# A change to a kernel

A Trainium2 kernel in raw Bass for eight cores. Each change is traced through the code before it is run; then its result is given, and at the end why.

## The inputs

From the reference program:

~~~python
D_MODEL = 1024
BATCH = 8
SEQ = 2048
DEPTH = 2
DEC_BATCH = 128
DEC_SEQ = 8
PAST_LEN = 16384
N_EVEN = (DEPTH + 1) // 2
N_ODD = DEPTH // 2
W_A = D_MODEL // 2
W_B = D_MODEL // 2
W_C = D_MODEL
CONV_A_WIDTH = 3
CONV_B_WIDTH = 31
POOL_WINDOWS = (2, 4, 8, 16)
N_POOL_GROUPS = len(POOL_WINDOWS)
POOL_GROUP = W_C // N_POOL_GROUPS
POOL_BUF = max(POOL_WINDOWS) - 1
PLE_DIM = 256
EVEN_SPLITS = (W_A, W_A, W_A, W_A, W_B, W_B, W_B)
IN_EVEN = sum(EVEN_SPLITS)
IN_ODD = 2 * W_C
EPS = 1e-6
def setup_inputs(seed: int = 0) -> dict:
    key = jax.random.key(seed)
    ks = jax.random.split(key, 24)
    f = jnp.float32
    n = lambda k, s, sc=1.0: (jax.random.normal(k, s, f) * sc).astype(f)
    return {
        "x_prompt": n(ks[0], (BATCH, SEQ, D_MODEL)),
        "x_sample": n(ks[1], (DEC_BATCH, DEC_SEQ, D_MODEL)),
        "state_conv_a": n(ks[2], (N_EVEN, DEC_BATCH, CONV_A_WIDTH - 1, W_A)),
        "state_conv_b": n(ks[3], (N_EVEN, DEC_BATCH, CONV_B_WIDTH - 1, W_B)),
        "state_pool": n(ks[4], (N_ODD, DEC_BATCH, POOL_BUF, W_C)),
        "p_prompt": n(ks[5], (DEPTH, BATCH, SEQ, PLE_DIM)),
        "p_sample": n(ks[6], (DEPTH, DEC_BATCH, DEC_SEQ, PLE_DIM)),
        "norm_g": 1.0 + n(ks[7], (DEPTH, D_MODEL), 0.02),
        "w_in_even": n(ks[8], (N_EVEN, D_MODEL, IN_EVEN), D_MODEL ** -0.5),
        "conv_a_w": n(ks[9], (N_EVEN, CONV_A_WIDTH, W_A), CONV_A_WIDTH ** -0.5),
        "conv_b_w": n(ks[10], (N_EVEN, CONV_B_WIDTH, W_B), CONV_B_WIDTH ** -0.5),
        "conv_b_bias": n(ks[11], (N_EVEN, W_B), 0.02),
        "ln_b_gamma": 1.0 + n(ks[12], (N_EVEN, W_B), 0.02),
        "ln_b_beta": n(ks[13], (N_EVEN, W_B), 0.02),
        "w_out_even": n(ks[14], (N_EVEN, W_A + W_B, D_MODEL), (W_A + W_B) ** -0.5),
        "w_in_odd": n(ks[15], (N_ODD, D_MODEL, IN_ODD), D_MODEL ** -0.5),
        "pool_map": n(ks[16], (N_ODD, N_POOL_GROUPS, POOL_GROUP, POOL_GROUP), POOL_GROUP ** -0.5),
        "pool_scale": 1.0 + n(ks[17], (N_ODD, W_C), 0.1),
        "w_out_odd": n(ks[18], (N_ODD, W_C, D_MODEL), W_C ** -0.5),
        "ple_proj": n(ks[19], (DEPTH, PLE_DIM, D_MODEL), PLE_DIM ** -0.5),
        "ple_gate": n(ks[20], (DEPTH, D_MODEL, D_MODEL), D_MODEL ** -0.5),
        "final_norm_g": 1.0 + n(ks[21], (D_MODEL,), 0.02),
    }
~~~

## The kernel

This version passes the check below. Parts that the changes do not touch are left out, as marked.

~~~python
import contextlib
import numpy as np
import concourse.bass as bass
import concourse.mybir as mybir
from concourse.bass_utils import run_bass_kernel_spmd
F32, BF16 = mybir.dt.float32, mybir.dt.bfloat16
ALU = mybir.AluOpType
AF = mybir.ActivationFunctionType
EPS = 1e-6
NCORES = 8
NSLOT = 4
GW = 612
# ... lines 13 to 17 left out
CHUNKS = dict(PIECES)
OFFS = dict(zip([n for n, _ in PIECES], np.cumsum([0] + [128 * 256 * k for _, k in PIECES]).tolist()))
WTOTAL = sum(128 * 256 * k for _, k in PIECES)
class Unit:
    def __init__(self, kind, ti, npt):
        self.kind, self.ti = kind, ti
        self.S = kind == "S"
        self.T = 128 if self.S else 512
        self.first = not self.S and ti == 0
        self.last = self.S or ti == npt - 1
        self.odd = not self.S and ti % 2 == 1
        self.phase = 1 if self.S else ti // 2
    def v(self, ap):
        return ap.rearrange("p (s t) -> p s t", t=8) if self.S else ap
    def tap(self, ext, c, H, k):
        if not self.S:
            return ext[:, c, k:k + 512]
        L = H + 8
        return ext[:, c, 0:16 * L].rearrange("p (s l) -> p s l", l=L)[:, :, k:k + 8]
    def new(self, ext, c, H):
        return self.tap(ext, c, H, H)
def groups_of(it, un):
    st = it[0]
# ... lines 41 to 43 left out
def master_plan(NPT):
    S = NPT
    P = [("P0", 0, 0)]
    def norm(u, i):
        return [("NR", u, (i, c)) for c in range(8)]
    def ys(u, *js):
        return [("Y", u, j) for j in js]
    def A(u, j):
        return [("A", u, j), ("AD", u, j)]
    def seq(text, **unit):
        out = []
        for word in text.split():
# ... lines 56 to 61 stand in the diff
        more = not s
# ... lines 63 to 119 stand in the diff
    if st == "X":
        return [("sqx", (u, i))]
    if st == "N":
# ... lines 123 to 146 left out
def dve_events(it, un):
    st, u, i = it
# ... lines 149 to 156 left out
    if st == "F":
        return ([] if un.S or u == 0 else [("gh", (u, i))]) + [("glu", (u, i))] + ([("gl32", (u, i))] if un.last else [])
    if st == "C":
        return [("xbb", (u, i))]
    if st == "ST":
        return [("m2", u), ("var", u)]
    if st == "Y":
        return [("xc", (u, i)), ("xn", (u, i))] + ([("yb", (u, i - 1))] if i else []) + ([("yb", (u, 3))] if i == 3 else [])
    if st == "A":
        return ([] if un.S else [("ch", (u, i))]) + [("cx", (u, i))] + ([] if un.S else [("cs", (u, i))])
    if st == "AD":
        return [(k, (u, i)) for k in ("a1", "a2", "a3", "ya")] + ([("nas", 0)] if un.S and i == 3 else [])
    if st == "O":
        return [("hO", (u, *i))]
    if st == "G":
# ... lines 172 to 180 stand in the diff
    if st == "UH":
        return [("uh", (u, i))]
    return []
def build(NPT):
    S = NPT
    nc = bass.Bass("TRN2", target_bir_lowering=False)
    def din(name, shape):
        return nc.dram_tensor(name, list(shape), F32, kind="ExternalInput").ap()
    def dout(name, shape):
        return nc.dram_tensor(name, list(shape), F32, kind="ExternalOutput").ap()
# ... lines 191 to 195 left out
    cst = din("cst", [128, 96])
    wts = din("wts", [WTOTAL])
    y_p = dout("y_p", [NPT, 128, 8, 512]); y_s = dout("y_s", [128, 8, 128])
# ... lines 199 to 205 stand in the diff
    ring = [sb(f"ring{i}", [128, 10 * 256], BF16) for i in range(NSLOT)]
    big = [sb(f"big{i}", [128, 8, 528]) for i in range(3)]
    hbf2 = [sb(f"hbf{i}", [128, 8, 512], BF16) for i in range(2)]
# ... lines 209 to 214 left out
    hu = sb("hu", [128, 8, 15])
    X4 = [sb(f"X4_{i}", [128, 4 * GW], BF16) for i in range(2)]
    W4 = sb("W4", [128, 16, 8, 32], BF16)
# ... lines 218 to 224 stand in the diff
    sdt = sb("sdt", [128, 512])
    cst_sb = sb("cst_sb", [128, 96])
    pa = sb("pa", [128, 4, 37]); pb = sb("pb", [128, 8, 4])
# ... lines 228 to 244 left out
    cnt_t = cst_sb[:, 0:64]
# ... lines 246 to 273 left out
    B = [bufs_of(u) for u in range(NPT + 1)]
# ... lines 275 to 284 left out
        st, u, i = it
# ... lines 286 to 295 left out
        if st in ("U", "Z"):
# ... lines 297 to 299 left out
        if st in ("O", "G"):
            return two(f"{st}{i[0]}", i[1])
        return []
    first_group = {}
    ng = 0
    for it in plan:
        first_group[it] = ng
        ng += groups_of(it, units[it[1]])
    table = {}
    def count(kind, key, by=1):
        table.setdefault(kind, {})
        table[kind][key] = by * (len(table[kind]) + 1)
    for it in plan:
        for kind, key in act_events(it, units[it[1]]):
            count(kind, key)
        for kind, key in dve_events(it, units[it[1]]):
# ... lines 316 to 323 left out
    for it in plan:
# ... lines 325 to 334 left out
    et_no, et_reader, c_no, c_item = {}, [], {}, []
    a_no, a_key, z_no, z_key, y_no, y_key = {}, [], {}, [], {}, []
    for it in plan:
        st, u, i = it
# ... lines 339 to 345 left out
        elif st == "C":
            c_no[(u, i)] = len(c_item); c_item.append(it)
        elif st == "A":
# ... lines 349 to 355 stand in the diff
        if st == "P0":
            sp_plan += [("x", 0, 0), ("PB",), ("x", 0, 1), ("cst",), ("w4",), ("x", 1, 0), ("x", 1, 1), ("PA",)]
        for n, use in enumerate(first_use):
# ... lines 359 to 366 left out
            sp_plan += [("x", S, 0), ("sta",)]
        if st == "G" and u != S and i[1] == 7:
            if i[0] == 0:
# ... lines 370 to 388 stand in the diff
            sp_plan.append(("na_s",))
        if it in (("Y", S, 3), ("PL", S, 0)):
            sp_plan.append(("stp", 0 if st == "Y" else 1))
# ... lines 392 to 397 left out
    def dma_kind(d):
        if d[0] == "w":
            return f"ring{d[1] % NSLOT}", 1
        if d[0] in ("x", "y"):
# ... lines 402 to 414 stand in the diff
            table.setdefault(kind, {})
            table[kind][d] = max(table[kind].values(), default=0) + 16 * by
            dma_sem[d] = kind
    sm = {kind: es.enter_context(nc.semaphore(f"s_{kind}")) for kind in table}
    class Waits:
        def __init__(self, e):
            self.e, self.seen = e, {}
        def wait_ge(self, kind, *key):
            v = at(kind, *key)
            if self.seen.get(kind, 0) < v:
                self.seen[kind] = v
                self.e.wait_ge(sm[kind], v)
        def landed(self, *d):
            kind = dma_sem[d]
            v = table[kind][d]
            if self.seen.get(kind, 0) < v:
                self.seen[kind] = v
                self.e.wait_ge(sm[kind], v)
    def conv_row(u):
        return GW if u == S else 544
# ... lines 435 to 439 left out
    for it in plan:
        st, u, i = it
        un = units[u]
# ... lines 443 to 478 left out
    def pe_program(pe):
        w = Waits(pe)
        def fresh(g):
            if g >= 8:
                kind, key = bank_free[g - 8]
                w.wait_ge(kind, *(key if isinstance(key, tuple) else (key,)))
            return bank(g)
        for it in plan:
# ... lines 487 to 492 left out
            if st == "N":
                bk = fresh(g)
                w.wait_ge("setup", 1)
                for c in range(8):
# ... lines 497 to 500 left out
                    src = b.sqx if i == 0 else b.sq
                    ins = pe.matmul(bk[:, 0:T], lhsT=onesb[:], rhs=src[:, c, 0:T], start=(c == 0), stop=(c == 7))
                ins.then_inc(sm["mm"], 1)
            elif st == "F":
# ... lines 505 to 508 left out
                cols = [(wv[0], 0), (wv[0], 128), (wv[1], zc)]
# ... lines 510 to 609 left out
            elif st in ("U", "Z"):
                bk = fresh(g)
                for c in (range(4) if un.S else (i % 2,)):
# ... lines 613 to 615 left out
                    for k in range(8):
                        w.wait_ge("nrm", u, 1, k)
                        ins = pe.matmul(out, lhsT=wv[c // 2][:, k, c0:c0 + 128], rhs=b.hbf[:, k, 0:T], start=(k == 0), stop=(k == 7))
                ins.then_inc(sm["mm"], 1)
            elif st == "M":
                bk = fresh(g)
                for c in (range(i * 4, i * 4 + 4) if un.S else (i,)):
                    grp, hh = c // 2, c % 2
                    wt = wv[grp % 2 if un.S else 0]
# ... lines 625 to 633 stand in the diff
    def act_program(act):
        w = Waits(act)
# ... lines 636 to 642 left out
        def et_free(it):
            n = et_no[it]
            if n >= 2:
                kind, key = et_reader[n - 2]
                w.wait_ge(kind, *key)
            return et[n % 2]
        def h_copy(u, l, c):
            b, un = B[u], units[u]
            w.wait_ge("hO", u, l, c)
            lo, hi = (c * 4, c * 4 + 4) if un.S else (c, c + 1)
            act.activation(out=b.hbf[:, lo:hi, 0:un.T], in_=b.hT[:, lo:hi, 0:un.T], func=AF.Copy).then_inc(sm["hbO"], 1)
        def square_gate(u, l, c):
            b, un = B[u], units[u]
            w.wait_ge("hG", u, l, c)
            lo, hi = (c * 4, c * 4 + 4) if un.S else (c, c + 1)
            act.activation(out=b.sq[:, lo:hi, 0:un.T], in_=b.hT[:, lo:hi, 0:un.T], func=AF.Square).then_inc(sm["sqG"], 1)
        tables("natural_log_exp_and_others")
        for it in plan:
# ... lines 661 to 686 left out
            elif st == "F":
# ... lines 688 to 695 left out
                if un.last and i == 3:
                    w.wait_ge("gl32", u, 3)
                    act.activation(out=b.gl32, in_=b.gl32, func=AF.Copy, scale=0.5).then_inc(sm["nb"], 1)
            elif st == "C":
                w.wait_ge("mm", g)
                if u == 2:
                    w.landed("y", 0, 0)
# ... lines 703 to 709 stand in the diff
                w.wait_ge("mm", last_group(it))
                if u in (2, 3):
                    w.wait_ge("nrm", u - 2, 2, 7)
# ... lines 713 to 752 left out
            elif st == "U4":
                for c in range(4):
                    w.wait_ge("mm", g + c)
                    act.activation(out=un.new(b.ue, c, 15), in_=bank(g + c)[:, 0:T], func=AF.Copy).then_inc(sm["ue"], 1)
            elif st == "U" and un.S:
                w.wait_ge("mm", g)
                w.landed("stp", i)
                dst = b.ue[:].rearrange("p c (s l) -> p c s l", l=23)[:, :, :, 15:23]
                act.activation(out=dst, in_=bank(g)[:].rearrange("p (c s t) -> p c s t", s=16, t=8), func=AF.Copy).then_inc(sm["ue"], 1)
                act.activation(out=npn[:, i * 4:i * 4 + 4, :].rearrange("p c t -> p (c t)"), in_=bank(g)[:], func=AF.Copy).then_inc(sm["npn"], 1)
# ... lines 763 to 776 stand in the diff
                n = z_no[(u, i)]
                if n >= 8:
                    w.wait_ge("ym", *z_key[n - 8])
                act.activation(out=zst[n % 8], in_=bank(g)[:], func=AF.Silu).then_inc(sm["zs"], 1)
    def dve_program(dve):
        w = Waits(dve)
        def y_b(u, j):
            T = units[u].T
            b = B[u]
            w.wait_ge("sy", u, j)
            w.wait_ge("szb", u, j)
            dve.tensor_tensor(out=b.ycat[:, 4 + j, 0:T], in0=et[et_no[("Y", u, j)] % 2][:, 0:T], in1=b.szb[:, j, 0:T], op=ALU.mult).then_inc(sm["yb"], 1)
        def h_add(u, l, c, bk):
            b, un = B[u], units[u]
            lo, hi = (c * 4, c * 4 + 4) if un.S else (c, c + 1)
            h = b.hT[:, lo:hi, 0:un.T].rearrange("p c t -> p (c t)")
            dve.tensor_tensor(out=h, in0=bk[:], in1=h, op=ALU.add).then_inc(sm["hO"], 1)
        for it in plan:
            st, u, i = it
            un, b = units[u], B[u]
            T = un.T
            g = first_group[it]
            L = 16 * 23 if un.S else 15 + 512
            if st == "P0":
                dve.memset(onesb[:], 1.0).then_inc(sm["setup"], 1)
                dve.memset(c512[:], 1.0 / 512.0).then_inc(sm["setup"], 1)
                for p in range(2):
                    dve.memset(glu2[p][:, :, 0:30], 0.0)
# ... lines 805 to 807 left out
                dve.memset(glus[:, :, 608:GW], 0.0).then_inc(sm["setup"], 1)
# ... lines 809 to 817 left out
            elif st == "NR":
# ... lines 819 to 826 left out
                if n == 0 and u in (2, 3):
                    w.wait_ge("mm", last_group(("G", u - 2, (1, 7))))
                dst = (b.hT if n == 2 else b.hbf)[:, c, 0:T]
                rr = b.lnm if n == 2 else b.rr
                dve.scalar_tensor_tensor(out=dst, in0=b.hT[:, c, 0:T], scalar=gv(c, n), in1=rr[:, 0:T], op0=ALU.mult, op1=ALU.mult).then_inc(sm["nrm"], 1)
# ... lines 832 to 843 stand in the diff
                dve.scalar_tensor_tensor(out=un.new(b.glu, i, 30), in0=un.v(e[:, 0:T]), scalar=1.0, in1=un.v(bank(g)[:, 0:T]),
                                         op0=ALU.add, op1=ALU.mult).then_inc(sm["glu"], 1)
                if un.last:
                    n = 128 if un.S else 32
                    dve.scalar_tensor_tensor(out=b.gl32[:, i, 0:n], in0=e[:, T - n:T], scalar=1.0, in1=bank(g)[:, T - n:T],
                                             op0=ALU.add, op1=ALU.mult).then_inc(sm["gl32"], 1)
            elif st == "SB":
                w.landed("stb")
                dst = glus[:, :, 0:608].rearrange("p j (s l) -> p j s l", l=38)[:, :, :, 0:30]
# ... lines 853 to 863 left out
            elif st == "Y":
                n = y_no[it]
                if n:
                    w.wait_ge("xn", *y_key[n - 1])
                w.wait_ge("var", u)
                dve.tensor_tensor(out=dt_[0][:, 0:T], in0=b.xb[:, i, 0:T], in1=b.lnm[:, 0:T], op=ALU.subtract).then_inc(sm["xc"], 1)
                w.wait_ge("rs", u)
                w.wait_ge("xc", u, i)
                if n >= 2:
                    w.wait_ge("sy", *y_key[n - 2])
                dve.tensor_tensor(out=xnt[n % 2][:, 0:T], in0=dt_[0][:, 0:T], in1=b.lnr[:, 0:T], op=ALU.mult).then_inc(sm["xn"], 1)
                if i:
                    y_b(u, i - 1)
                if i == 3:
                    y_b(u, 3)
            elif st == "A":
                n = a_no[(u, i)]
                if un.S:
                    w.landed("sta")
                else:
# ... lines 884 to 886 left out
                w.wait_ge("sza", u, i) if un.S else w.wait_ge("mm", g + 1)
# ... lines 888 to 892 left out
            elif st == "AD":
                n = a_no[(u, i)]
                ga = first_group[("A", u, i)]
# ... lines 896 to 899 left out
                dve.scalar_tensor_tensor(out=un.v(dt_[2][:, 0:T]), in0=un.tap(b.cxe, cj, 2, 1), scalar=cawv(i, 1), in1=un.v(qt[n % 2][:, 0:T]),
                                         op0=ALU.mult, op1=ALU.add).then_inc(sm["a1"], 1)
                w.wait_ge("a1", u, i)
                dve.scalar_tensor_tensor(out=un.v(dt_[3][:, 0:T]), in0=un.tap(b.cxe, cj, 2, 2), scalar=cawv(i, 2), in1=un.v(dt_[2][:, 0:T]),
                                         op0=ALU.mult, op1=ALU.add).then_inc(sm["a2"], 1)
                w.wait_ge("a2", u, i)
                w.wait_ge("mm", last_group(("A", u, i)) if un.S else ga + 2)
                dve.tensor_tensor(out=dt_[1][:, 0:T], in0=pg, in1=dt_[3][:, 0:T], op=ALU.mult).then_inc(sm["a3"], 1)
                w.wait_ge("a3", u, i)
                w.wait_ge("sza", u, i)
                dve.tensor_tensor(out=b.ycat[:, i, 0:T], in0=dt_[1][:, 0:T], in1=qt[2 + n % 2][:, 0:T], op=ALU.mult).then_inc(sm["ya"], 1)
                if un.S and i == 3:
                    dve.tensor_copy(out=nas, in_=b.cxe[:].rearrange("p j (s l) -> p j s l", l=10)[:, :, :, 8:10]).then_inc(sm["nas"], 1)
            elif st == "O":
                w.wait_ge("mm", g)
                h_add(u, *i, bank(g))
            elif st == "G":
                l, oc = i
                w.wait_ge("gth", u, l, oc)
                w.wait_ge("mm", g + 1)
                d = dt_[et_no[it] % 2]
                dve.scalar_tensor_tensor(out=d[:, 0:512], in0=et[et_no[it] % 2][:], scalar=1.0, in1=bank(g + 1)[:], op0=ALU.add, op1=ALU.mult).then_inc(sm["gt"], 1)
                w.wait_ge("gt", u, l, oc)
                w.wait_ge("hbO", u, l, oc)
                lo, hi = (oc * 4, oc * 4 + 4) if un.S else (oc, oc + 1)
# ... lines 925 to 956 stand in the diff
                z = zst[z_no[(u, i)] % 8]
                for c in (range(i * 4, i * 4 + 4) if un.S else (i,)):
                    o = (c % 4) * 128 if un.S else 0
                    dve.scalar_tensor_tensor(out=b.ycat[:, c, 0:T], in0=bank(g)[:, o:o + T], scalar=pscv(c), in1=z[:, o:o + T], op0=ALU.mult, op1=ALU.mult).then_inc(sm["ym"], 1)
# ... lines 961 to 965 left out
                    dve.tensor_copy(out=b.ue[:, :, 0:15], in_=hu[:, h:h + 4, :]).then_inc(sm["uh"], 1)
                elif i % 2 == 0:
                    w.wait_ge("ue", u - 1, h + 3)
                    dve.tensor_copy(out=b.ue[:, :, 0:15], in_=B[u - 1].ue[:, :, 512:527]).then_inc(sm["uh"], 1)
                else:
                    w.wait_ge("ue", u, h + 3)
                    dve.tensor_copy(out=hu[:, h:h + 4, :], in_=b.ue[:, :, 512:527]).then_inc(sm["uh"], 1)
    def issue(e, w, d):
        sem = sm[dma_sem[d]]
# ... lines 975 to 980 left out
        elif d[0] == "w4":
            e.dma_start(out=w4h[:], in_=w4).then_inc(sem, 16)
        elif d[0] == "sta":
            e.dma_start(out=cxes[:], in_=sta).then_inc(sem, 16)
        elif d[0] == "stb":
            w.wait_ge("mm", last_group(("ST", 0, 0)))
            e.dma_start(out=stage, in_=stb).then_inc(sem, 16)
        elif d[0] == "stp":
# ... lines 989 to 995 stand in the diff
            name = loads[n][1]
            size = 256 * CHUNKS[name]
            if n >= NSLOT:
                w.wait_ge("mm", wlast[n - NSLOT])
            if n in (0, 1):
                w.landed("x", 0, n)
            src = wts[OFFS[name]:OFFS[name] + 128 * size].rearrange("(p n) -> p n", p=128)
            e.dma_start(out=ring[n % NSLOT][:, 0:size], in_=src).then_inc(sem, 16)
        elif d[0] == "x":
            u, h = d[1], d[2]
            if u == S:
# ... lines 1007 to 1016 stand in the diff
            if u == S:
# ... lines 1018 to 1025 stand in the diff
                e.dma_start(out=pTs[:], in_=psm).then_inc(sem, 16)
            else:
                if l:
                    w.wait_ge("mm", last_group(("G", u, (0, 7))))
# ... lines 1030 to 1054 stand in the diff
        elif d[0] == "nb_new":
            w.wait_ge("nb", S)
            e.dma_start(out=nb_new, in_=gl32s[:]).then_inc(sem, 16)
        elif d[0] == "np_new":
            w.wait_ge("npn", 1)
            e.dma_start(out=np_new, in_=npn).then_inc(sem, 16)
# ... lines 1061 to 1069 left out
        elif d[0] == "old":
            e.dma_start(out=nb_old, in_=stb_rows[:, 8:30, :]).then_inc(sem, 16)
            e.dma_start(out=np_old, in_=stp_rows[:, 8:15, :]).then_inc(sem, 16)
# ... lines 1073 to 1075 left out
            issue(pool, w, d)
    def sp_program(sp):
        w = Waits(sp)
# ... lines 1079 to 1085 stand in the diff
    def _(e):
        pe_program(e)
    @block.scalar
    def _(e):
        act_program(e)
    @block.vector
    def _(e):
        dve_program(e)
    @block.gpsimd
    def _(e):
        pool_program(e)
    @block.sync
    def _(e):
# ... lines 1099 to 1106 left out
    return c
def chunked(a):
# ... lines 1109 to 1114 stand in the diff
    for j in range(4):
        views[f"Fa{j}"] = ie[:, 4:6, j, SHUFFLE].reshape(1024, 256)
        views[f"Aa{j}"] = ie[:, 1:3, j].reshape(1024, 256)
        views[f"Ab{j}"] = ie[:, 0:4:3, j].reshape(1024, 256)
    for h in range(2):
# ... lines 1120 to 1130 stand in the diff
                w_in_odd, pool_map, pool_scale, w_out_odd, ple_proj, ple_gate, final_norm_g):
# ... lines 1132 to 1138 stand in the diff
    def ext(st, new, width):
        s, r, ft = st.shape
        out = np.zeros((128, ft // 128, width), np.float32)
        e = np.zeros((128, ft // 128, s, r + new), np.float32)
        e[:, :, :, 0:r] = st.reshape(s, r, ft // 128, 128).transpose(3, 2, 0, 1)
        out[:, :, 0:s * (r + new)] = e.reshape(128, ft // 128, s * (r + new))
        return out
    return {
        "xp": f(x_prompt[i].reshape(NPT, 512, 8, 128).transpose(0, 3, 2, 1)),
        "xs": f(x_sample[s0:s0 + 16].reshape(128, 8, 128).transpose(2, 1, 0)),
# ... lines 1149 to 1155 stand in the diff
    }
_NC_CACHE = {}
def kernel(**inputs):
    inputs = {k: np.asarray(v) for k, v in inputs.items()}
    NPT = inputs["x_prompt"].shape[1] // 512
    if NPT not in _NC_CACHE:
# ... lines 1162 to 1166 left out
    R = res.results
    def rows(a, per):
        c = a.shape[1]
        return a.reshape(128, c, -1, per).transpose(2, 3, 1, 0).reshape(-1, per, c * 128)
    y_prompt = np.stack([R[i]["y_p"].transpose(0, 3, 2, 1).reshape(NPT * 512, 1024) for i in range(NCORES)], 0)
# ... lines 1172 to 1180 stand in the diff
~~~

## The check

Each version is built for the chip and then run in the instruction-level simulator with its race detector on. The run must end, and the outputs must be finite and agree with the reference within bounds. A version can fail by a data race, a semaphore race, a deadlock, NaN or inf, wrong values, a read of memory that it has not written, or a refusal by the build. The simulator fills memory that was never written with NaN and refuses most reads of bytes that still belong to an earlier tile. The race detector takes semaphore waits and drains, with what follows from them, as order. Queue order serves between TensorE's matmuls and transposes, except in the row-tile case below; on another engine it does not order a compute instruction's write after an earlier compute instruction's read, whatever the distance. It also counts as data races, when nothing orders them, two engines on one PSUM bank and 32-partition quadrant, reads included; two matmuls from different row tiles of one tiling mode into one bank and quadrant; and two Pool instructions in which different Q7 cores both read or both write the same 16 partitions, the cores being counted from each operand's start partition. A wait on an engine's compute instruction covers its earlier compute instructions. Most reads of SBUF or PSUM bytes last written under another tensor's name are refused, padding included.

## Change 1, to the kernel above

~~~diff
--- before.py
+++ after.py
@@ -56,6 +56,15 @@
             st, u, j = word[:-2], unit[word[-2]], int(word[-1])
             out += A(u, j) if st == "A" else [(st, u, j)]
         return out
+    def weave(*lists):
+        out = []
+        for n, it in enumerate(lists[0]):
+            out.append(it)
+            for other in lists[1:]:
+                out += other[n:n + 1]
+        for other in lists[1:]:
+            out += other[len(lists[0]):]
+        return out
     for t in range(NPT // 2):
         a, b = 2 * t, 2 * t + 1
         s = t == NPT // 2 - 1
@@ -63,57 +72,52 @@
         if t == 0:
             q = lambda text: seq(text, a=a, b=b)
             P += [("X", a, n) for n in range(4)] + [("N", a, 0)] + norm(a, 0)
-            P += q("Fa0") + [("W4", 0, 0)] + [("X", b, n) for n in range(4)] + q("Fa1 XCa0") + [("N", b, 0)] + norm(b, 0)
-            P += q("Fb0 XCa1 Fb1 Aa0 Ca0 XCb0 Ab0 Ca1 XCb1 Fa2 Cb0 Fb2 Cb1 XCa2 Fa3 XCb2 Fb3 Ca2 XCa3 Aa1 Cb2 XCb3 Ab1 Ca3 Aa2 Cb3")
-            P += [("ST", a, 0), ("ST", b, 0)] + q("Ab2") + ys(a, 0) + q("Aa3") + ys(a, 1, 2) + q("Ab3") + ys(a, 3) + ys(b, 0, 1, 2, 3)
+            P += q("Fa0 XCa0") + [("W4", 0, 0)] + [("X", b, n) for n in range(4)] + q("Fa1 XCa1") + [("N", b, 0)] + norm(b, 0)
+            P += q("Fb0 Ca0 XCb0 Fb1 Ca1 XCb1 Fa2 Cb0 XCa2 Fb2 Cb1 XCb2 Fa3 Ca2 XCa3 Fb3 Cb2 XCb3 Aa0 Ca3 Ab0 Cb3")
+            P += [("ST", a, 0), ("ST", b, 0)] + q("Aa1") + ys(a, 0) + q("Ab1") + ys(a, 1) + q("Aa2") + ys(a, 2) + q("Ab2") + ys(a, 3)
+            P += q("Aa3") + ys(b, 0, 1) + q("Ab3") + ys(b, 2, 3)
         else:
             q = lambda text: seq(text, a=a, b=b, S=S)
-            P += q("Fa0") + [("N", a - 1, 2)] + norm(a - 2, 2) + q("FS0 Fa1") + norm(a - 1, 2)
-            P += q("XCa0 FS1 XCS0 Aa0 Ca0 XCa1 AS0 CS0 XCS1") + [("XL", b, 0)] + q("Fa2 Ca1 FS2 CS1 Fa3 XCa2 FS3 XCS2")
-            P += [("X", b, n) for n in range(4)] + q("Aa1") + [("N", b, 0)] + q("Ca2") + norm(b, 0) + q("XCa3 AS1 CS2 XCS3")
-            P += q("Fb0 Ca3 Fb1 XCb0 CS3 XCb1") + [("ST", a, 0), ("ST", S, 0)] + q("Ab0 Cb0") + ys(a, 0, 1) + q("Aa2") + ys(a, 2, 3)
-            P += q("AS2 Cb1") + ys(S, 0, 1) + q("Ab2") + ys(S, 2, 3) + q("Fb2 Fb3 XCb2 XCb3 Ab1 Aa3 Cb2 AS3 Cb3") + [("ST", b, 0)]
-            P += q("Ab3") + ys(b, 0, 1, 2, 3)
-        group = (a, S, b) if s else (a, b)
-        def block(st, l, h):
-            out = []
-            for u in group:
-                out += [(st, u, (l, h))] if u == S else [(st, u, (l, c)) for c in range(4 * h, 4 * h + 4)]
-            return out
-        P += block("O", 0, 0) + block("O", 0, 1) + ([("SB", S, 0)] if more else []) + block("G", 0, 0)
-        g = block("G", 0, 1)
-        P += g[:-2] + [("N", a, 1)] + g[-2:] + ([("N", S, 1)] if s else [])
-        P += [("UH", a, 0)] + norm(a, 1) + (norm(S, 1) if s else [])
-        P += [("U4", a, 0), ("N", b, 1)] + norm(b, 1) + [("Z", a, c) for c in range(4)]
-        P += [("UH", b, 0)] + [("PL", a, c) for c in range(4)]
+            na, nb = norm(a - 2, 2), norm(a - 1, 2)
+            P += na[:4] + q("Fa0 XCa0") + [("YS", a - 2, 0), ("N", a - 1, 2)] + na[4:] + q("FS0 XCS0") + [("YS", a - 2, 1)]
+            P += q("Fa1") + nb[:4] + q("FS1 Ca0") + [("YS", a - 1, 0)] + q("XCa1 Fa2") + nb[4:] + q("CS0 XCS1 FS2 Ca1 XCa2") + [("YS", a - 1, 1)]
+            P += q("Fa3 CS1 XCS2 FS3 Ca2 XCa3 CS2 XCS3 Aa0") + [("XL", b, 0)] + q("Ca3 AS0 CS3") + [("ST", a, 0), ("ST", S, 0)]
+            P += q("Aa1") + ys(a, 0, 1) + q("AS1") + [("X", b, n) for n in range(4)] + [("N", b, 0)] + norm(b, 0) + ys(S, 0, 1)
+            P += q("Fb0 XCb0 Fb1 XCb1 Aa2") + ys(a, 2, 3) + q("AS2 Cb0") + ys(S, 2, 3) + q("Ab2 Cb1 Fb2 XCb2 Fb3 XCb3 Ab0 Cb2 Ab1 Cb3")
+            P += [("ST", b, 0)] + q("Aa3") + ys(b, 0) + q("AS3") + ys(b, 1) + q("Ab3") + ys(b, 2, 3)
+        def block(st, l):
+            one = lambda u: [(st, u, (l, c)) for c in range(2 if u == S else 8)]
+            return one(a) + (one(S) if s else []), one(b)
+        oa, ob = block("O", 0)
+        ga, gb = block("G", 0)
+        P += oa + ob + ([("SB", S, 0)] if more else []) + ga
+        P += gb[:2] + [("N", a, 1)] + ([("N", S, 1)] if s else []) + weave(gb[2:], norm(a, 1), norm(S, 1) if s else [])
+        P += [("UH", a, 0), ("U4", a, 0), ("N", b, 1)] + norm(b, 1) + [("Z", a, c) for c in range(4)]
+        P += [("UH", b, 0), ("PL", a, 0), ("PL", a, 1)]
         if s:
             P += [("U", S, 0), ("Z", S, 0)]
         P += [("U4", b, 0)] + [("M", a, c) for c in range(4)]
         P += [("PL", S, 0)] if s else []
-        P += [("Z", b, c) for c in range(4)] + [("UH", b, 1)] + [("PL", b, c) for c in range(4)]
+        P += [("Z", b, c) for c in range(4)] + [("UH", b, 1), ("PL", b, 0), ("PL", b, 1)]
         P += [("M", S, 0)] if s else []
         P += [("UH", a, 1)] + [("U", a, c) for c in range(4, 8)]
         P += [("M", b, c) for c in range(4)]
         P += [("U", S, 1)] if s else []
-        P += [("UH", b, 2)] + [("PL", a, c) for c in range(4, 8)]
+        P += [("UH", b, 2), ("PL", a, 2), ("PL", a, 3)]
         P += [("U", b, c) for c in range(4, 8)] + [("Z", a, c) for c in range(4, 8)]
         P += [("Z", S, 1), ("PL", S, 1)] if s else []
-        P += [("UH", b, 3)] + [("PL", b, c) for c in range(4, 8)]
+        P += [("UH", b, 3), ("PL", b, 2), ("PL", b, 3)]
         P += [("M", a, c) for c in range(4, 8)]
         P += [("M", S, 1)] if s else []
-        o = block("O", 1, 0) + block("O", 1, 1)
-        P += [("Z", b, c) for c in range(4, 8)] + o[:4] + [("M", b, c) for c in range(4, 8)]
-        o = o[4:]
+        oa, ob = block("O", 1)
+        ga, gb = block("G", 1)
+        P += [("Z", b, c) for c in range(4, 8)] + oa[:4] + [("M", b, c) for c in range(4, 8)] + oa[4:]
         if more:
-            o[4:4] = [("X", a + 2, n) for n in range(2)]
-            o += [("X", a + 2, n) for n in range(2, 4)] + [("X", S, n) for n in range(2)] + [("N", a + 2, 0), ("N", S, 0)]
-        P += o + block("G", 1, 0)
-        g = block("G", 1, 1)
-        if more:
-            nr = norm(a + 2, 0)
-            P += g[:4] + g[4:5] + nr[0:2] + g[5:6] + nr[2:4] + [("N", a, 2)] + g[6:7] + nr[4:6] + g[7:8] + nr[6:8] + norm(S, 0)
+            x = [("X", a + 2, n) for n in range(4)]
+            P += ob[:4] + x[:2] + ob[4:] + x[2:] + [("X", S, n) for n in range(2)] + [("N", a + 2, 0), ("N", S, 0)] + ga
+            P += weave(gb[:4], norm(a + 2, 0)) + [("N", a, 2)] + gb[4:] + norm(S, 0)
         else:
-            P += g[:-2] + [("N", a, 2), ("N", S, 2)] + g[-2:] + norm(a, 2) + norm(S, 2) + [("N", b, 2)] + norm(b, 2)
+            P += ob + ga + gb[:2] + [("N", a, 2), ("N", S, 2)] + weave(gb[2:], norm(a, 2), norm(S, 2)) + [("N", b, 2)] + norm(b, 2)
     return P
 def act_events(it, un):
     st, u, i = it
@@ -172,9 +176,9 @@
         return [("gt", (u, *i)), ("hG", (u, *i))]
     if st == "PL":
         out = []
-        for c in (range(i * 4, i * 4 + 4) if un.S else (i,)):
-            out += [("pl", (u, c, k)) for k in range(c // 2 + 1)] + [("yp", (u, c))]
-            out += [("fx", (u, c, 0)), ("fx", (u, c, 1))] if un.first else []
+        for p in (range(i * 2, i * 2 + 2) if un.S else (i,)):
+            out += [("pl", (u, p, k)) for k in range(4 - p)] + ([("yh", (u, p))] if un.S else []) + [("yp", (u, p))]
+            out += [("fx", (u, p, 0)), ("fx", (u, p, 1))] if un.first else []
         return out
     if st == "M":
         return [("ym", (u, c)) for c in (range(i * 4, i * 4 + 4) if un.S else (i,))]
@@ -199,7 +203,6 @@
     na_p = dout("na_p", [128, 4, 2]); nb_p = dout("nb_p", [128, 4, 32]); np_p = dout("np_p", [128, 8, 15])
     na_s = dout("na_s", [128, 4, 16, 2]); nb_new = dout("nb_new", [128, 4, 128]); np_new = dout("np_new", [128, 8, 128])
     nb_old = dout("nb_old", [16, 22, 512]); np_old = dout("np_old", [16, 7, 1024])
-    gscr = nc.dram_tensor("gscr", [NPT + 1, 4, 128 * GW], BF16).ap()
     es = contextlib.ExitStack()
     def sb(name, shape, dt=F32):
         return es.enter_context(nc.sbuf_tensor(name, list(shape), dt))
@@ -218,7 +221,9 @@
     w4h = sb("w4h", [128, 16, 8])
     lnm2 = [sb(f"lnm{i}", [128, 512]) for i in range(2)]
     rr2 = [sb(f"rr{i}", [128, 512]) for i in range(2)]
-    dt_ = [sb(f"dt{i}", [128, 528]) for i in range(4)]
+    dts = sb("dts", [128, 4, 528])
+    dt_ = [dts[:, i, :] for i in range(4)]
+    dt2 = [dts[:, 0:2, :], dts[:, 2:4, :]]
     et = [sb(f"et{i}", [128, 512]) for i in range(2)]
     qt = [sb(f"qt{i}", [128, 512]) for i in range(4)]
     xnt = [sb(f"xnt{i}", [128, 512]) for i in range(2)]
@@ -349,7 +354,7 @@
             a_no[(u, i)] = len(a_key); a_key.append((u, i))
         elif st == "Z":
             z_no[(u, i)] = len(z_key); z_key.append((u, i * 4 + 3) if u == S else (u, i))
-    sp_plan, pool_plan = [], []
+    sp_plan, pool_plan, act_plan = [], [], []
     issued = 0
     for it in plan:
         st, u, i = it
@@ -370,19 +375,21 @@
                 pool_plan.append(("p", u, 1))
             elif u + 2 < S:
                 pool_plan.append(("p", u + 2, 0))
-        if st == "F":
-            sp_plan.append(("g", u, i))
         if st == "XC":
             sp_plan.append(("x4", u, i))
         if it == ("O", 0, (1, 0)):
             sp_plan += [("x", 2, 0), ("x", 2, 1)]
         if st == "XL":
-            sp_plan += [("x", u, 0), ("x", u, 1)]
+            act_plan += [("x", u, 0), ("x", u, 1)]
+        if st == "YS":
+            act_plan.append(("y", u, i))
         if st == "NR" and i[0] == 2:
             if u == S:
                 sp_plan += [("y", S, 0)] if i[1] == 7 else []
-            elif i[1] in (3, 7):
+            elif u == 2 and i[1] in (3, 7):
                 sp_plan.append(("y", u, i[1] // 4))
+            elif u == 3 and i[1] % 2:
+                sp_plan.append(("y", u, i[1] // 2))
         if it == ("F", S, 3):
             sp_plan.append(("nb_new",))
         if it == ("AD", S, 3):
@@ -402,13 +409,13 @@
             return (f"{d[0]}{d[1] % 2}{d[2]}" if d[1] != S else f"{d[0]}S"), 1
         if d[0] == "p":
             return "pS" if d[1] == S else f"p{d[1] % 2}", 1
-        if d[0] in ("g", "x4"):
-            return f"{d[0]}_{c_no[(d[1], d[2])] % (4 if d[0] == 'g' else 2)}", 1
+        if d[0] == "x4":
+            return f"x4_{c_no[(d[1], d[2])] % 2}", 4
         if d[0] == "old":
             return "old", 2
         return d[0], 1
     dma_sem = {}
-    for q, queue in (("sp", sp_plan), ("pool", pool_plan)):
+    for q, queue in (("sp", sp_plan), ("pool", pool_plan), ("act", act_plan)):
         for d in queue:
             kind, by = dma_kind(d)
             kind = f"{kind}_{q}"
@@ -625,9 +632,11 @@
                     out = bk[:, (c % 4) * 128:(c % 4) * 128 + 128] if un.S else bk[:, 0:T]
                     for k2 in range(2):
                         if un.first:
-                            w.wait_ge("fx", u, 2 * grp + k2, 1)
+                            w.wait_ge("fx", u, grp, 1)
                         else:
-                            w.wait_ge("yp", u, 2 * grp + k2)
+                            if un.S:
+                                w.wait_ge("yh", u, grp)
+                            w.wait_ge("yp", u, grp)
                         ins = pe.matmul(out, lhsT=wt[:, 8 + k2, hh * 128:(hh + 1) * 128], rhs=b.ycat[:, 2 * grp + k2, 0:T],
                                         start=(k2 == 0), stop=(k2 == 1))
                 ins.then_inc(sm["mm"], 1)
@@ -703,7 +712,7 @@
                     w.landed("y", 0, 1)
                 act.activation(out=b.xb[:, i, 0:T], in_=bank(g)[:, 0:T], func=AF.Identity, bias=biasv(i)).then_inc(sm["xb"], 1)
                 if u in (1, 3, S):
-                    w.landed("g", u if un.S else u - 1, i)
+                    w.landed("x4", u if un.S else u - 1, i)
                 act.activation(out=b.sqc[:, i, 0:T], in_=bank(g)[:, 0:T], func=AF.Square, bias=biasv(i)).then_inc(sm["sqb"], 1)
             elif st == "ST":
                 tables("natural_log_exp_and_others")
@@ -763,14 +772,19 @@
             elif st == "U":
                 w.wait_ge("mm", g)
                 if un.first:
-                    w.wait_ge("fx", u, i - 4, 1)
+                    w.wait_ge("fx", u, (i - 4) // 2, 1)
                 else:
-                    w.wait_ge("yp", u, i - 4)
+                    w.wait_ge("yp", u, (i - 4) // 2)
                 if un.odd:
                     w.wait_ge("uh", u, 1)
                 else:
                     w.wait_ge("uh", u + 1, 0)
                 act.activation(out=un.new(b.ue, i % 4, 15), in_=bank(g)[:, 0:T], func=AF.Copy).then_inc(sm["ue"], 1)
+            elif st == "YS":
+                issue(act, w, ("y", u, i))
+            elif st == "XL":
+                issue(act, w, ("x", u, 0))
+                issue(act, w, ("x", u, 1))
             elif st == "Z":
                 tables("silu_and_others")
                 w.wait_ge("mm", g)
@@ -832,12 +846,12 @@
             elif st == "F":
                 if not un.S and u:
                     if u >= 2:
-                        w.landed("g", u - 2, i)
+                        w.landed("x4", u - 2, i)
                         w.wait_ge("mm", last_group(("ST", 1, 0)))
                     w.wait_ge("glu", u - 1, i)
                     dve.tensor_copy(out=b.glu[:, i, 0:30], in_=B[u - 1].glu[:, i, 512:542]).then_inc(sm["gh"], 1)
                     if u >= 2 and not un.odd:
-                        w.landed("g", u - 2, i)
+                        w.landed("x4", u - 2, i)
                 w.wait_ge("th", u, i)
                 w.wait_ge("szb", u, i) if un.S else w.wait_ge("mm", g)
                 e = et[et_no[it] % 2]
@@ -925,32 +939,42 @@
                 h = b.hT[:, lo:hi, 0:T].rearrange("p c t -> p (c t)")
                 dve.scalar_tensor_tensor(out=h, in0=d[:, 0:512], scalar=0.5, in1=h, op0=ALU.mult, op1=ALU.add).then_inc(sm["hG"], 1)
             elif st == "PL":
-                for c in (range(i * 4, i * 4 + 4) if un.S else (i,)):
-                    grp = c // 2
-                    win = 2 << grp
-                    w.wait_ge("ue", u, i if un.S else c)
+                for p in (range(i * 2, i * 2 + 2) if un.S else (i,)):
+                    win = 16 >> p
+                    c = (2 * p) % 4
+                    w.wait_ge("ue", u, i if un.S else 2 * p + 1)
                     if not un.S:
-                        w.wait_ge("uh", u, (2 if un.odd else 1) if c >= 4 else 0)
-                    cur, lo = b.ue[:, c % 4, :], 0
-                    for lvl in range(grp + 1):
+                        w.wait_ge("uh", u, (2 if un.odd else 1) if p >= 2 else 0)
+                    ue = b.ue[:, c:c + 2, :]
+                    cur, lo = ue, 0
+                    for lvl in range(4 - p):
                         sh = 1 << lvl
                         if lvl:
-                            w.wait_ge("pl", u, c, lvl - 1)
-                        nxt = dt_[lvl]
+                            w.wait_ge("pl", u, p, lvl - 1)
+                        nxt = dt2[lvl % 2]
                         lo += sh
-                        dve.tensor_tensor(out=nxt[:, lo:L], in0=cur[:, lo:L], in1=cur[:, lo - sh:L - sh], op=ALU.add).then_inc(sm["pl"], 1)
+                        dve.tensor_tensor(out=nxt[:, :, lo:L], in0=cur[:, :, lo:L], in1=cur[:, :, lo - sh:L - sh], op=ALU.add).then_inc(sm["pl"], 1)
                         cur = nxt
-                    w.wait_ge("pl", u, c, grp)
-                    wn = cur[:, 0:16 * 23].rearrange("p (s l) -> p s l", l=23)[:, :, 15:23] if un.S else cur[:, 15:15 + 512]
-                    dve.scalar_tensor_tensor(out=un.v(b.ycat[:, c, 0:T]), in0=wn, scalar=1.0 / float(win), in1=un.new(b.ue, c % 4, 15),
-                                             op0=ALU.mult, op1=ALU.subtract).then_inc(sm["yp"], 1)
-                    w.wait_ge("yp", u, c)
+                    w.wait_ge("pl", u, p, 3 - p)
+                    dst = b.ycat[:, 2 * p:2 * p + 2, 0:T]
+                    if un.S:
+                        seqs = lambda ap, h: ap[:, h, 0:16 * 23].rearrange("p (s l) -> p s l", l=23)[:, :, 15:23]
+                        dve.scalar_tensor_tensor(out=un.v(dst[:, 0, :]), in0=seqs(cur, 0), scalar=1.0 / float(win), in1=seqs(ue, 0),
+                                                 op0=ALU.mult, op1=ALU.subtract).then_inc(sm["yh"], 1)
+                        dve.scalar_tensor_tensor(out=un.v(dst[:, 1, :]), in0=seqs(cur, 1), scalar=1.0 / float(win), in1=seqs(ue, 1),
+                                                 op0=ALU.mult, op1=ALU.subtract).then_inc(sm["yp"], 1)
+                        w.wait_ge("yh", u, p)
+                    else:
+                        dve.scalar_tensor_tensor(out=dst, in0=cur[:, :, 15:527], scalar=1.0 / float(win), in1=ue[:, :, 15:527],
+                                                 op0=ALU.mult, op1=ALU.subtract).then_inc(sm["yp"], 1)
+                    w.wait_ge("yp", u, p)
                     if un.first:
-                        f1 = dt_[0] if grp else dt_[1]
-                        dve.tensor_tensor(out=f1[:, 0:16], in0=cur[:, 15:31], in1=cnt_t[:, grp * 16:(grp + 1) * 16], op=ALU.mult).then_inc(sm["fx"], 1)
-                        w.wait_ge("fx", u, c, 0)
-                        dve.tensor_tensor(out=b.ycat[:, c, 0:16], in0=f1[:, 0:16], in1=b.ue[:, c % 4, 15:31], op=ALU.subtract).then_inc(sm["fx"], 1)
-                        w.wait_ge("fx", u, c, 1)
+                        f1 = dt2[p % 2][:, :, 0:16]
+                        cnt = cnt_t[:, (3 - p) * 16:(4 - p) * 16].unsqueeze(1).broadcast_to([128, 2, 16])
+                        dve.tensor_tensor(out=f1, in0=cur[:, :, 15:31], in1=cnt, op=ALU.mult).then_inc(sm["fx"], 1)
+                        w.wait_ge("fx", u, p, 0)
+                        dve.tensor_tensor(out=b.ycat[:, 2 * p:2 * p + 2, 0:16], in0=f1, in1=ue[:, :, 15:31], op=ALU.subtract).then_inc(sm["fx"], 1)
+                        w.wait_ge("fx", u, p, 1)
             elif st == "M":
                 w.wait_ge("mm", g if un.S else first_group[("M", u, i | 1)])
                 w.wait_ge("zs", u, i)
@@ -989,7 +1013,7 @@
             if d[1] == 0:
                 w.wait_ge("xc", S, 3)
             else:
-                w.wait_ge("yp", S, 3)
+                w.wait_ge("yp", S, 1)
             e.dma_start(out=ues[:], in_=stp[:, d[1] * 4:d[1] * 4 + 4, :]).then_inc(sem, 16)
         elif d[0] == "w":
             n = d[1]
@@ -1007,10 +1031,12 @@
                 e.dma_start(out=hTs[:], in_=xs).then_inc(sem, 16)
             else:
                 if u == 2:
-                    w.wait_ge("yp", 1, 7)
+                    w.wait_ge("yp", 1, 3)
                     w.wait_ge("uh", 1, 3)
                 elif u == 3:
                     w.landed("y", 1, h)
+                elif u == 1:
+                    w.landed("w", 0)
                 e.dma_start(out=B[u].hT[:, h * 4:h * 4 + 4, 0:512], in_=xp[u][:, h * 4:h * 4 + 4, :]).then_inc(sem, 16)
         elif d[0] == "y":
             u, h = d[1], d[2]
@@ -1018,8 +1044,9 @@
                 w.wait_ge("nrm", S, 2, 7)
                 e.dma_start(out=y_s, in_=hTs[:]).then_inc(sem, 16)
             else:
-                w.wait_ge("nrm", u, 2, h * 4 + 3)
-                e.dma_start(out=y_p[u][:, h * 4:h * 4 + 4, :], in_=B[u].hT[:, h * 4:h * 4 + 4, 0:512]).then_inc(sem, 16)
+                n = 2 if u == 3 else 4
+                w.wait_ge("nrm", u, 2, h * n + n - 1)
+                e.dma_start(out=y_p[u][:, h * n:h * n + n, :], in_=B[u].hT[:, h * n:h * n + n, 0:512]).then_inc(sem, 16)
         elif d[0] == "p":
             u, l = d[1], d[2]
             if u == S:
@@ -1030,25 +1057,19 @@
                 elif u >= 2:
                     w.wait_ge("mm", last_group(("G", u - 2, (1, 7))))
                 e.dma_start(out=pT2[u % 2][:], in_=pp[u][:, 2 * l:2 * l + 2, :]).then_inc(sem, 16)
-        elif d[0] == "g":
+        elif d[0] == "x4":
             u, j = d[1], d[2]
+            n = c_no[(u, j)]
+            if n >= 2:
+                w.wait_ge("mm", first_group[c_item[n - 2]])
             w.wait_ge("setup", 4)
             if u == S:
                 w.wait_ge("st2", 0)
             w.wait_ge("glu", u, j)
             width = conv_row(u)
-            dst = gscr[u, j, 0:128 * width].rearrange("(p w) -> p w", w=width)
-            e.dma_start(out=dst, in_=B[u].glu[:, j, 0:width]).then_inc(sem, 16)
-        elif d[0] == "x4":
-            u, j = d[1], d[2]
-            n = c_no[(u, j)]
-            if n >= 2:
-                w.wait_ge("mm", first_group[c_item[n - 2]])
-            w.landed("g", u, j)
-            size = 4 * conv_row(u)
-            rows = gscr[u, j]
-            src = bass.AP(tensor=rows.tensor, offset=rows.offset, ap=[[1, 4], [size, 32], [1, size - 4]])
-            e.dma_start(out=X4[n % 2][:, 0:size - 4], in_=src).then_inc(sem, 16)
+            dst = X4[n % 2][:, 0:4 * width].rearrange("p (q w) -> p q w", q=4)
+            for tap in range(4):
+                e.dma_start(out=dst[32 * tap:32 * tap + 32, :, 0:width - 4], in_=B[u].glu[:, j, tap:tap + width - 4]).then_inc(sem, 16)
         elif d[0] == "na_s":
             w.wait_ge("nas", 0)
             e.dma_start(out=na_s, in_=nas).then_inc(sem, 16)
@@ -1079,7 +1100,7 @@
         for d in sp_plan:
             issue(sp, w, d)
         for kind in table:
-            if kind.endswith("_sp") or kind.endswith("_pool"):
+            if kind.endswith(("_sp", "_pool", "_act")):
                 sp.wait_ge(sm[kind], max(table[kind].values()))
     block = es.enter_context(nc.Block())
     @block.tensor
@@ -1109,6 +1130,7 @@
     return a.reshape(-1, 128, a.shape[-1]).transpose(1, 0, 2)
 SHUFFLE = np.arange(128).reshape(4, 32).T.reshape(-1)
 UNSHUFFLE = np.argsort(SHUFFLE)
+GROUPS = [6, 7, 4, 5, 2, 3, 0, 1]
 def weight_pieces(w_in_even, w_out_even, w_in_odd, pool_map, w_out_odd, ple_proj, ple_gate):
     ie = w_in_even[0].reshape(1024, 7, 4, 128)
     views = {}
@@ -1120,11 +1142,12 @@
         views[f"Fz{h}"] = ie[:, 6, 2 * h:2 * h + 2].reshape(1024, 256)
     for o in range(4):
         cols = slice(o * 256, (o + 1) * 256)
-        views[f"O0{o}"], views[f"O1{o}"] = w_out_even[0][:, cols], w_out_odd[0][:, cols]
+        views[f"O0{o}"], views[f"O1{o}"] = w_out_even[0][:, cols], w_out_odd[0].reshape(4, 256, 1024)[::-1].reshape(1024, 1024)[:, cols]
         for l in range(2):
             views[f"G{l}{o}"] = np.concatenate([ple_gate[l][:, cols], ple_proj[l][:, cols]], 0)
-        views[f"U{o}"] = w_in_odd[0][:, cols]
-        views[f"Z{o}"] = np.concatenate([w_in_odd[0][:, 1024 + o * 256:1024 + (o + 1) * 256], pool_map[0][o]], 0)
+        n = 3 - o
+        views[f"U{o}"] = w_in_odd[0][:, n * 256:(n + 1) * 256]
+        views[f"Z{o}"] = np.concatenate([w_in_odd[0][:, 1024 + n * 256:1024 + (n + 1) * 256], pool_map[0][n]], 0)
     return np.concatenate([np.ascontiguousarray(chunked(views[n]), dtype=np.float32).reshape(-1) for n, _ in PIECES])
 def core_inputs(i, NPT, wts, x_prompt, x_sample, state_conv_a, state_conv_b, state_pool, p_prompt, p_sample,
                 norm_g, w_in_even, conv_a_w, conv_b_w, conv_b_bias, ln_b_gamma, ln_b_beta, w_out_even,
@@ -1132,7 +1155,7 @@
     f = lambda a: np.ascontiguousarray(a, dtype=np.float32)
     s0 = i * 16
     PA = np.concatenate([conv_a_w[0], conv_b_w[0], conv_b_bias, ln_b_gamma, ln_b_beta], axis=0)
-    PB = np.concatenate([norm_g, pool_scale, final_norm_g[None, :]], axis=0)
+    PB = np.concatenate([norm_g, pool_scale.reshape(1, 4, 256)[:, ::-1].reshape(1, 1024), final_norm_g[None, :]], axis=0)
     taps = np.zeros((32, 512), np.float32)
     taps[0:31] = conv_b_w[0]
     w4 = taps.reshape(8, 4, 4, 4, 32).transpose(1, 4, 2, 3, 0).reshape(128, 16, 8)
@@ -1149,7 +1172,7 @@
         "pp": f(p_prompt[:, i].reshape(2, NPT, 512, 2, 128).transpose(1, 4, 0, 3, 2).reshape(NPT, 128, 4, 512)),
         "psm": f(p_sample[:, s0:s0 + 16].reshape(2, 128, 2, 128).transpose(3, 0, 2, 1).reshape(128, 4, 128)),
         "sta": f(ext(state_conv_a[0, s0:s0 + 16], 8, 160)), "stb": f(state_conv_b[0, s0:s0 + 16].reshape(16, 30, 4, 128).transpose(3, 2, 0, 1)[SHUFFLE]),
-        "stp": f(ext(state_pool[0, s0:s0 + 16], 8, 368)),
+        "stp": f(ext(state_pool[0, s0:s0 + 16], 8, 368)[:, GROUPS]),
         "stb_rows": f(state_conv_b[0, s0:s0 + 16]), "stp_rows": f(state_pool[0, s0:s0 + 16]),
         "PA": f(PA.reshape(37, 4, 128).transpose(2, 1, 0)), "PB": f(PB.reshape(4, 8, 128).transpose(2, 1, 0)), "w4": f(w4),
         "cst": make_consts(), "wts": wts,
@@ -1172,9 +1195,9 @@
     y_sample = np.concatenate([rows(R[i]["y_s"], 8) for i in range(NCORES)], 0)
     na_p = np.stack([rows(R[i]["na_p"], 2)[0] for i in range(NCORES)], 0)[None]
     nb_p = np.stack([rows(R[i]["nb_p"][UNSHUFFLE], 32)[0, 2:32] for i in range(NCORES)], 0)[None]
-    np_p = np.stack([rows(R[i]["np_p"], 15)[0] for i in range(NCORES)], 0)[None]
+    np_p = np.stack([rows(R[i]["np_p"][:, GROUPS], 15)[0] for i in range(NCORES)], 0)[None]
     na_s = np.concatenate([rows(R[i]["na_s"].reshape(128, 4, 32), 2) for i in range(NCORES)], 0)[None]
     nb_s = np.concatenate([np.concatenate([R[i]["nb_old"], rows(R[i]["nb_new"][UNSHUFFLE], 8)], 1) for i in range(NCORES)], 0)[None]
-    np_s = np.concatenate([np.concatenate([R[i]["np_old"], rows(R[i]["np_new"], 8)], 1) for i in range(NCORES)], 0)[None]
+    np_s = np.concatenate([np.concatenate([R[i]["np_old"], rows(R[i]["np_new"][:, GROUPS], 8)], 1) for i in range(NCORES)], 0)[None]
     f = lambda a: np.ascontiguousarray(a, dtype=np.float32)
     return tuple(f(a) for a in (y_prompt, y_sample, na_p, nb_p, np_p, na_s, nb_s, np_s))
~~~

### Trace

**1. The diff, hunk by hunk.**
- `weave`, `master_plan`: item order of both pairs changes. `YS` items are new, and `PL` counts chunk pairs.
- `dve_events` and DVE `PL`: keys `pl`, `yp`, `fx` go by pair p, with `yh` new for S. `dts` replaces `dt0..3`, with views `dt_` and `dt2`.
- `gscr` and the `g` DMAs go. `x4` becomes four SBUF-to-SBUF DMAs, 64 per use.
- `act_plan`: y(0), y(1) and x(3) are issued by ACT. y(3) is in quarters, and x(1) waits for w0.
- PE `M` and ACT `U`, `C`: waits renamed to the new keys.
- Host: pool groups reversed (`GROUPS`, `U`, `Z`, `O1`, `PB`, `stp`, `np_*`).

**2. The four `x4` DMAs.** Does the new layout equal the old?
- The old source `[[1, 4], [size, 32], [1, size - 4]]`, size = 4·width, put row 4r+q, shifted by tap, at partition 32·tap+r, block q.
- The new destination `[32, 4, width-4]`, fed by 128 rows in order, puts row 4r+q in the same place. Both hold 128·(width-4) elements.
- For width 544, columns 0..539 are filled. The last tap group starts at 28 and needs 28+512 = 540. For S, 608 = 16·38 are filled.
- dim 0 of each side carries the partitions, as the Trainium skill's DMA page requires. The old `glu` DMA into bf16 `gscr` went through SP, where that page allows no cast, so `glu` is bf16 like `X4`.

The semaphore rises by 64, matching `by` = 4, and use n waits for the C matmul of use n-2, so no two uses overlap on it. Layout and count agree.

**3. Ring order of `X4`.** Do the `XC` and `C` orders match?
- First pair, both: a0 a1 b0 b1 a2 b2 a3 b3.
- Second pair, both: a0 S0 a1 S1 a2 S2 a3 S3 b0 b1 b2 b3.

They match, and each `XC` follows its `F`.

**4. Pooling buffers.** p=0 has window 16 and levels writing `dt2[0]`, `dt2[1]`, `dt2[0]`, `dt2[1]`. Level 2 overwrites `dt2[0]` after the wait on `pl` 1, the reader.
- The final buffer is `dt2[(3-p)%2]` and `f1` is `dt2[p%2]`. For p = 0..3 the pairs are (1,0), (0,1), (1,0), (0,1), never equal.
- The next pair's first write follows `w.wait_ge("yp", u, p)`. In unit 0 it also follows the `fx` waits.
- Does the last `G` of the preceding phase still read `dts`? The first `PL` waits for `ue`, hence for U4, hence for `nrm(a,1,7)`, which follows G(b,0,7) on the Vector queue.

No hazard is left there.

**5. Group reversal.** Position p carries group 3-p, window 2<<(3-p) = 16>>p, and counts at `(3 - p) * 16`. `U`, `Z`, `pool_scale`, the rows of `w_out_odd` and `stp` are reversed alike. `GROUPS` is its own inverse, so `np_p` and `np_new` come back in order. `U` item i overwrites chunk i%4 after `yp` of pair (i-4)//2, in unit 0 after its second `fx`, the right reader. M waits for `yh` as well as `yp` for S.

**6. ACT-issued DMAs.** y(0,0) waits for `nrm(0,2,3)`, whose `NR` items precede `YS`. N(0,2) stands at the end of the first pair. y(1,·) precedes `XL`, so x(3) can wait for it. In unit 3, `h * 2 + 1` fits the quarters. x(1) waits for w0, which itself waits only for x(0,0) in the printed lines. No cycle shows.

**7. The two-slot `et` ring under the new second-pair order.** The users printed are F (`e = et[et_no[it] % 2]`), Y (`in0=et[et_no[("Y", u, j)] % 2]` in `y_b`) and G. ACT takes a slot through `et_free`, which for n >= 2 waits on `et_reader[n - 2]`.

The reader of a Y slot is `yb`. Vector emits `yb(u, i-1)` inside the *next* Y of the same unit: `if i: y_b(u, i - 1)`.

The new plan for a=2, b=3, S=4 reads `q("Aa1") + ys(a, 0, 1) + q("AS1")`, then X and norm for b, then `ys(S, 0, 1)`, then `q("Fb0 XCb0 Fb1 XCb1 Aa2") + ys(a, 2, 3)`. X, N, NR and A do not appear among the printed `et` users. Numbering slot uses from k:

| use | n | slot parity | read by | emitted on Vector in |
|---|---|---|---|---|
| Y(a,0) | k | 0 | yb(a,0) | Y(a,1) |
| Y(a,1) | k+1 | 1 | yb(a,1) | Y(a,2) |
| Y(S,0) | k+2 | 0 | yb(S,0) | Y(S,1) |
| Y(S,1) | k+3 | 1 | yb(S,1) | Y(S,2) |
| F(b,0) | k+4 | 0 | glu(b,0) | F(b,0) |
| F(b,1) | k+5 | 1 | glu(b,1) | F(b,1) |

Can Y(S,1) get its slot? Slot parity 1 holds Y(a,1)'s data until `yb(a,1)`, which Vector runs in Y(a,2). On Vector, F(b,0) and F(b,1) come first. F(b,0) there begins with `w.wait_ge("th", u, i)`, and ACT produces `th(b,0)` in F(b,0), after Y(S,1) in plan order.

So ACT at Y(S,1) waits for `yb(a,1)`. Vector finishes Y(S,1), whose `y_b(S,0)` needs only `sy(S,0)`, and stops at F(b,0) on `th(b,0)`. ACT stands in front of that. This is a cycle.

**8. Could something break the cycle?** The lines that fill `et_no` and `et_reader`, and ACT's Y branch, are left out.
- Could ACT write `sy` later than the plan item? F(b,1) shows the cycle without that question. Its slot k+5 follows Y(S,1) at k+3, read by `yb(S,1)`, which Vector runs only in Y(S,2), after its own F(b,1) has waited for `th(b,1)`. Delaying `sy` only moves `yb(S,1)` later.
- Could `yb` be run early? Y(S,0) has i = 0 and emits none, and Y(S,1) emits only `yb(S,0)`. `dve_events` says the same.
- Could the ring be deeper? `et` is `for i in range(2)`.
- Could the slot wait name something other than `yb`? `yb` is the instruction that reads the slot, so an earlier event would leave a read after overwrite. `et_free` exists to prevent that.

The old order ran `ys(a, 0, 1)`, `Aa2`, `ys(a, 2, 3)` before the first Y of S, so `yb(a,1)` came with no F or other unit's Y between. The first pair of the new plan also keeps a's four Y items ahead of b's, with only A items between. The fault is confined to the second pair.

**9. Remaining places.** The weave keeps two G items between G(a,·,7) (or S's last G) and N(a,·), as before. norm(a+2,0) has its wait on G(u-2,(1,7)). `unsqueeze(1).broadcast_to` on `cnt_t` is a step-0 source, and a two-input add or multiply may read it. No sooner fault is seen.

**10. Forecast.** The Scalar–Vector cycle at Y(S,1), or at the latest F(b,1), of the second pair does not depend on timing. It rests on printed plan text, the two-slot ring and the placement of `y_b`. No race or wrong value was found that would be met earlier. The run is expected to stop there with instructions waiting on each other. The one reserve is the unprinted `et_reader` entries.

Verdict before the run: it deadlocks (chance of passing: 5 in 100).

### Result

The version deadlocked.

~~~text
DeadlockException: Deadlock detected!
simulate(): machine quiescent with 5 timeline(s) still parked — deadlock:
  Core 0: ACT waits for DVE, DVE waits for ACT.
  Core 0: ACT is stuck at I-5683 (EventSemaphore, just before kernel.py:735): s_yb (Sem131) is 10 and must be >= 11. DVE I-7118 (TensorTensor, kernel.py:802) would add 1, but comes 31 instructions after I-7087, where DVE is stuck; 9 more instructions would add to it.
  Core 0: DVE is stuck at I-7087 (EventSemaphore, just before kernel.py:858): s_th (Sem105) is 16 and must be >= 17. ACT I-5686 (Activation, kernel.py:701) would add 1, but comes 3 instructions after I-5683, where ACT is stuck; 3 more instructions would add to it.
  Core 0: PE is stuck at I-2860 (EventSemaphore, just before kernel.py:557): s_gl32 (Sem146) is 4 and must be >= 5. DVE I-7090 (TensorScalarPtr, kernel.py:862) would add 1, but comes 3 instructions after I-7087, where DVE is stuck; 3 more instructions would add to it.
  Core 0: SP is stuck at I-8096 (EventSemaphore, just before kernel.py:1072): s_glu (Sem107) is 16 and must be >= 17. DVE I-7089 (TensorScalarPtr, kernel.py:858) would add 1, but comes 2 instructions after I-7087, where DVE is stuck; 3 more instructions would add to it.
  Core 0: PL is stuck at I-7922 (EventSemaphore, just before kernel.py:1027): s_mm (Sem151) is 266 and must be >= 274. PE I-2868 (Matmult, kernel.py:557) would add 1, but comes 8 instructions after I-2860, where PE is stuck; 203 more instructions would add to it.
~~~

## Trying a fix

Step 7 found this cycle. ACT, at Y(S,1), needs s_yb 11, which is yb(a,1) in Y(a,2); DVE stops earlier, at F(b,0), for s_th 17. The repair must close each unit's Y run before another unit's Y or an F takes et slots.

~~~diff
--- before.py
+++ after.py
@@ -83,6 +83,6 @@
             P += q("Fa1") + nb[:4] + q("FS1 Ca0") + [("YS", a - 1, 0)] + q("XCa1 Fa2") + nb[4:] + q("CS0 XCS1 FS2 Ca1 XCa2") + [("YS", a - 1, 1)]
             P += q("Fa3 CS1 XCS2 FS3 Ca2 XCa3 CS2 XCS3 Aa0") + [("XL", b, 0)] + q("Ca3 AS0 CS3") + [("ST", a, 0), ("ST", S, 0)]
-            P += q("Aa1") + ys(a, 0, 1) + q("AS1") + [("X", b, n) for n in range(4)] + [("N", b, 0)] + norm(b, 0) + ys(S, 0, 1)
-            P += q("Fb0 XCb0 Fb1 XCb1 Aa2") + ys(a, 2, 3) + q("AS2 Cb0") + ys(S, 2, 3) + q("Ab2 Cb1 Fb2 XCb2 Fb3 XCb3 Ab0 Cb2 Ab1 Cb3")
+            P += q("Aa1") + ys(a, 0, 1, 2, 3) + q("AS1") + [("X", b, n) for n in range(4)] + [("N", b, 0)] + norm(b, 0)
+            P += q("Fb0 XCb0 Fb1 XCb1 Aa2 AS2 Cb0") + ys(S, 0, 1, 2, 3) + q("Ab2 Cb1 Fb2 XCb2 Fb3 XCb3 Ab0 Cb2 Ab1 Cb3")
             P += [("ST", b, 0)] + q("Aa3") + ys(b, 0) + q("AS3") + ys(b, 1) + q("Ab3") + ys(b, 2, 3)
         def block(st, l):
~~~

F(b,0) and F(b,1) now reuse slots whose readers yb(a,2) and yb(a,3) both stand in Y(a,3). Y(S,0) and Y(S,1) follow gl32(b,0) and gl32(b,1), and F(b,2) and F(b,3) follow yb(S,2) and yb(S,3). No weight or PSUM user among the printed lines moves, and stp 0 keeps its place. The remaining risk is a later fault that the deadlock hid, or a buffer alias in left-out lines. Chance of passing: 74 in 100.

The patched version passed the check.

The pass confirms that closing the Y runs removes the cycle; the patched version was not run on a chip. It cures the fault by plan order alone. It gives up the change's `Aa2` between Y(a,1) and Y(a,2), and the split of S's Y items around F(b,0) and F(b,1). The try's "must close each unit's Y run" is too strict: one F between two Y halves is safe.

## Why change 1 failed

A slot may be rewritten only after its reader, so that reader has to be emitted on Vector ahead of any wait that needs the writer or what ACT runs after it. With two slots and `yb` one Y late, one foreign slot use between two Y items is safe. With two, the second waits for the deferred `yb`, and the engines hang if Vector first meets a wait on that second use or on what ACT runs after it. The rule comes from `et_free`, `y_b` and the in-order queues. Before the change, no two foreign uses stood inside a unit's Y run. The same waits would hang a chip (not run).

The trace in hindsight. The forecast was right, with the right cause; step 7 decided it. The message confirms the stop at Y(S,1), so the F(b,1) fallback in step 8 was not needed. For this slot the left-out `et_reader` entry, the stated reserve, is settled: it names yb(a,1).

Step 7, "F(b,0) there begins with" the `th` wait, is false. For u=3 it begins with `w.landed("x4", u - 2, i)`, two further waits and the `gh` copy; the `th` wait follows. Also in step 7, that `y_b(S,0)` "needs only `sy(S,0)`" is false: `y_b` also runs `w.wait_ge("szb", u, j)`. Vector had already met that wait in F(S,0), so the cycle stands.

Step 9, "keeps two G items between G(a,·,7)" and N(a,·) "as before", is false for layer 1 of the first pair. `weave(gb[:4], norm(a + 2, 0)) + [("N", a, 2)]` puts four there, where the old plan had two.

To carry over. When a plan reorder interleaves units that share a ring of slots, list the slot uses in the new order. Check that each slot's deferred reader is emitted before its engine waits on that slot's next write or on anything that the writing engine runs after it.
